# A change to a kernel

A Trainium2 kernel in Tile for eight cores. Each change is traced through the code before it is run; then its result is given, and at the end why.

## The inputs

From the reference program:

~~~python
D_MODEL = 1024
BATCH = 1
SEQ = 512
DEPTH = 1
A_HEADS = 4
A_QK_DIM = 64
A_V_DIM = 128
A_WIDTH = A_HEADS * A_V_DIM
B_WIDTH = 512
B_CONV = 3
C_HEADDIM = 64
C_WIDTH = 512
C_HEADS = C_WIDTH // C_HEADDIM
C_GROUPS = 2
C_HPG = C_HEADS // C_GROUPS
C_STATE = 128
C_CONV = 4
C_CONV_CH = C_WIDTH + 2 * C_GROUPS * C_STATE
DT_MIN = 1e-3
DT_MAX = 1e-1
D_HEADS = 4
D_HEAD_DIM = 128
D_WIDTH = D_HEADS * D_HEAD_DIM
Q_BLOCK = 128
N_BRANCH = 4
BRANCH_WIDTH = 512
CHUNK = 64
D_FF = 2816
FFN_CONV = 3
EPS = 1e-6
NEG = -1e30
SPLITS = (A_HEADS * A_QK_DIM, A_HEADS * A_QK_DIM, A_WIDTH, A_WIDTH, A_HEADS, A_HEADS,
          B_WIDTH, B_WIDTH, B_WIDTH,
          C_WIDTH, C_CONV_CH, C_HEADS,
          D_WIDTH, D_WIDTH, D_WIDTH,
          N_BRANCH * D_MODEL)
P_IN = sum(SPLITS)
SPLIT_POINTS = tuple(int(v) for v in np.cumsum(SPLITS)[:-1])
kernel_name = 'hybrid_gated_mlstm_shortconv_ssd_stickbreak'
_drawn_inputs = setup_float32
def setup_float32(seed: int = 0) -> dict:
    key = jax.random.key(0)
    ks = jax.random.split(key, 22)
    f32 = jnp.float32
    def nrm(k, shape, scale):
        return jax.random.normal(k, shape, f32) * scale
    def gain(k, shape):
        return 1.0 + 0.1 * jax.random.normal(k, shape, f32)
    dt0 = jnp.exp(jax.random.uniform(ks[9], (DEPTH, C_HEADS), f32, math.log(DT_MIN), math.log(DT_MAX)))
    return {
        'x': nrm(ks[0], (BATCH, SEQ, D_MODEL), 1.0),
        'mix_norm_g': gain(ks[1], (DEPTH, D_MODEL)),
        'w_in': nrm(ks[2], (DEPTH, D_MODEL, P_IN), D_MODEL ** -0.5),
        'a_igate_b': nrm(ks[3], (DEPTH, A_HEADS), 0.1),
        'a_fgate_b': jnp.linspace(3.0, 6.0, A_HEADS, dtype=f32)[None, :] + nrm(ks[4], (DEPTH, A_HEADS), 0.1),
        'a_norm_g': gain(ks[5], (DEPTH, A_WIDTH)),
        'b_conv_w': nrm(ks[6], (DEPTH, B_CONV, B_WIDTH), B_CONV ** -0.5),
        'c_conv_w': nrm(ks[7], (DEPTH, C_CONV, C_CONV_CH), C_CONV ** -0.5),
        'c_conv_b': nrm(ks[8], (DEPTH, C_CONV_CH), 0.02),
        'c_dt_bias': jnp.log(jnp.expm1(dt0)),
        'c_a_log': jnp.log(jax.random.uniform(ks[10], (DEPTH, C_HEADS), f32, 1.0, 16.0)),
        'c_d_skip': gain(ks[11], (DEPTH, C_HEADS)),
        'c_norm_g': gain(ks[12], (DEPTH, C_WIDTH)),
        'w_lift': nrm(ks[13], (DEPTH, N_BRANCH, BRANCH_WIDTH, D_MODEL), BRANCH_WIDTH ** -0.5),
        'w_out': nrm(ks[14], (DEPTH, D_MODEL, D_MODEL), D_MODEL ** -0.5),
        'ffn_norm_g': gain(ks[15], (DEPTH, D_MODEL)),
        'w_up': nrm(ks[16], (DEPTH, D_MODEL, 2 * D_FF), D_MODEL ** -0.5),
        'ffn_conv_w': nrm(ks[17], (DEPTH, FFN_CONV, 2 * D_FF), FFN_CONV ** -0.5),
        'ffn_conv_b': nrm(ks[18], (DEPTH, 2 * D_FF), 0.02),
        'w_down': nrm(ks[19], (DEPTH, D_FF, D_MODEL), D_FF ** -0.5),
        'final_norm_g': gain(ks[20], (D_MODEL,)),
    }
def setup_float32(seed=0):
    import zlib
    import numpy as np
    out = dict(_drawn_inputs(seed))
    spreads = {}
    factors = {'a_igate_b': 8.0, 'c_conv_b': 5.022, 'ffn_conv_b': 4.88}
    for name, (base, spread) in spreads.items():
        noise = np.random.default_rng([zlib.crc32(name.encode()), seed]).standard_normal(out[name].shape)
        drawn = base * np.exp(spread * noise) if base else spread * noise
        out[name] = jnp.asarray(drawn.astype(out[name].dtype))
    for name, factor in factors.items():
        out[name] = (out[name] * factor).astype(out[name].dtype)
    return out
def setup_inputs():
    return {k: jnp.asarray(v).astype(jnp.bfloat16) for k, v in setup_float32(0).items()}
~~~

## The kernel

This version passes the check below.

~~~python
from contextlib import ExitStack
import concourse.bass as bass
from concourse import mybir
BF = mybir.dt.bfloat16
F32 = mybir.dt.float32
AF = mybir.ActivationFunctionType
ALU = mybir.AluOpType
AX = mybir.AxisListType
ALL = [list(range(8))]
EPS = 1e-6
NEG = -1e30
OFF = [0, 512, 896, 1152]
NLE = "natural_log_exp_and_others"
SIL = "silu_and_others"
C8 = ("core_a", "core_b", "hbm")
def input_shard_spec():
    return {
        "w_lift": (None, None, None, C8),
        "w_out": (None, None, C8),
        "w_down": (None, None, C8),
    }
def kernel(tc, ins, outs):
    nc = tc.nc
    out = outs[0]
    V, S, G, T, SP = nc.vector, nc.scalar, nc.gpsimd, nc.tensor, nc.sync
    x, w_in = ins["x"][0], ins["w_in"][0]
    es = ExitStack()
    P = es.enter_context(tc.sbuf_pool(name="sb", bufs=1))
    PS = es.enter_context(tc.psum_pool(name="ps", bufs=1))
    def sb(name, shape, dt=BF, tag=None):
        return P.tile(list(shape), dt, name=name, tag=tag or name)
    turn = [0]
    held = []
    def psum(shape=(128, 512), dt=F32, hold=False):
        while any(b == turn[0] for b, _ in held):
            turn[0] = (turn[0] + 1) % 8
        bank = turn[0]
        turn[0] = (bank + 1) % 8
        t = PS.tile(list(shape), dt, name="ps", tag=f"ps{bank}")
        if hold:
            held.append((bank, t))
        return t
    def drop(*tiles):
        for t in tiles:
            held[:] = [h for h in held if h[1] is not t]
    def mm(o, l, r, start, stop):
        T.matmul(o, l, r, start=start, stop=stop, skip_group_check=True)
    def act(o, i, f, **kw):
        return S.activation(o, i, f, **kw)
    xt = [sb(f"xt{i}", (128, 1024)) for i in range(4)]
    stg1 = sb("stg1", (8, 128))
    S.dma_start(out=stg1[:], in_=ins["mix_norm_g"][0].rearrange("(k p) -> k p", p=128))
    for tb in range(4):
        SP.dma_start(out=xt[tb][:], in_=x[tb * 128 : tb * 128 + 128, :])
    def masked(name, dt, base, op, fill):
        t = sb(name, (128, 128), dt)
        G.memset(t[:], base)
        G.affine_select(
            out=t[:], in_=t[:], pattern=[[1, 128]], compare_op=op, fill=fill, base=0, channel_multiplier=-1
        )
        return t[:]
    identb = masked("identb", BF, 1.0, ALU.is_equal, 0.0)
    identf = masked("identf", F32, 1.0, ALU.is_equal, 0.0)
    triuf = masked("triuf", F32, 1.0, ALU.is_ge, 0.0)
    pid = nc.partition_id()
    eps = sb("eps", (128, 1), F32)
    V.memset(eps[:], EPS)
    mhalf = sb("mhalf", (128, 4), F32)
    V.memset(mhalf[:], -0.5)
    onesf = sb("onesf", (128, 128), F32)
    V.memset(onesf[:], 1.0)
    onesb = sb("onesb", (128, 128))
    V.memset(onesb[:], 1.0)
    negones = sb("negones", (128, 128))
    V.memset(negones[:], -1.0)
    wmt = sb("wmt", (128, 512))
    V.memset(wmt[:], 0.0)
    s1 = sb("s1", (128, 520))
    V.memset(s1[:, 512:520], 0.0)
    s2 = sb("s2", (128, 512))
    hs = sb("hs", (128, 6, 258))
    V.memset(hs[:, :, 0:2], 0.0)
    vn = sb("vn", (128, 4, 385))
    V.memset(vn[:, :, 384:385], 1.0)
    stgc = sb("stgc", (64, 128))
    V.memset(stgc[:], 0.0)
    brow = sb("brow", (1, 32))
    qscs = sb("qscs", (128, 4), F32)
    V.memset(qscs[:, 2:4], 1.0)
    V.memset(qscs[0:64, 2:3], 0.125)
    V.memset(qscs[:, 0:1], 128.0 ** -0.5)
    V.memset(qscs[:, 1:2], 1.0)
    zero = sb("zero", (128, 512), F32)
    mincl = masked("mincl", F32, 0.0, ALU.is_ge, NEG)
    negtri = masked("negtri", BF, 0.0, ALU.is_gt, -1.0)
    mstrict = masked("mstrict", BF, 0.0, ALU.is_gt, NEG)
    ident2 = masked("ident2", BF, 2.0, ALU.is_equal, 0.0)
    G.memset(zero[:], 0.0)
    def warm(n):
        ps = psum()
        for _ in range(n):
            mm(ps[:], wmt[:, 0:128], wmt[:], True, True)
    es2 = ExitStack()
    es2.enter_context(
        tc.manual_schedule(
            engines={
                mybir.EngineType.PE, mybir.EngineType.Activation, mybir.EngineType.SP,
                mybir.EngineType.DVE, mybir.EngineType.Pool,
            }
        )
    )
    S.preload_act_table_set(NLE)
    warm(4)
    pg = psum((128, 8), BF)
    T.transpose(pg[:], stg1[:], identb[0:8, 0:8])
    g1 = sb("g1", (128, 8), F32)
    V.tensor_copy(g1[:], pg[:])
    ss = sb("ss", (128, 4), F32)
    rs = sb("rs", (128, 4))
    junk = sb("junk", (128, 1024))
    xnT = sb("xnT", (128, 8, 512))
    rrow = sb("rrow", (128, 512))
    pts = [psum((128, 2, 512), BF) for _ in range(4)]
    for tb in range(4):
        for k in range(8):
            T.transpose(
                pts[k // 2][:, k % 2, tb * 128 : tb * 128 + 128], xt[tb][:, k * 128 : k * 128 + 128], identb
            )
    warm(3)
    for tb in range(4):
        act(junk[:], xt[tb][:], AF.Square, accum_out=ss[:, tb : tb + 1])
    act(ss[:], ss[:], AF.Ln, scale=1.0 / 1024, bias=eps[:])
    act(rs[:], ss[:], AF.Exp, scale=-0.5)
    for k in (0, 1, 2, 3, 4, 5):
        V.tensor_scalar(xnT[:, k, :], pts[k // 2][:, k % 2, :], g1[:, k : k + 1], None, ALU.mult)
    for k in (6, 7):
        act(xnT[:, k, :], pts[k // 2][:, k % 2, :], AF.Identity, scale=g1[:, k : k + 1])
    def bcast_row(ps, cols, nb=4, bf=True):
        for b in range(nb):
            mm(ps[:, b * 128 : b * 128 + 128], cols(b).to_broadcast([128, 128]), identb if bf else identf, True, True)
    def hi_lo(dst, ps, n, e):
        V.tensor_scalar(dst[:, 0:n], ps[:], e, None, ALU.add)
        V.scalar_tensor_tensor(dst[:, n : 2 * n], ps[:], e, dst[:, 0:n], ALU.add, ALU.subtract)
    def projT(w, order=range(8)):
        ps = psum()
        for i, k in enumerate(order):
            mm(ps[:], w[:, k, :], xnT[:, k, :], i == 0, i == 7)
        return ps
    def wcols(dst, base, n):
        SP.dma_start(out=dst, in_=w_in[:, bass.ds(base, n)].rearrange("(k p) c -> p k c", p=128))
    W = [sb(f"W{i}", (128, 8, 128)) for i in range(7)]
    wnat = sb("wnat", (128, 8, 384))
    wsm = sb("wsm", (128, 8, 8))
    wg = [sb(f"wg{i}", (128, 8, 128)) for i in range(4)]
    sg = [sb(f"sg{i}", (128, 512)) for i in range(4)]
    bsel = sb("bsel", (128, 2), F32)
    Ah = sb("Ah", (128, 8), F32)
    nat8 = sb("nat8", (128, 4, 8), F32)
    l1p8 = sb("l1p8", (128, 4, 8), F32)
    pbs = sb("pbs", (128, 32), F32)
    pcs = sb("pcs", (128, 64), F32)
    qsc = sb("qsc", (128, 2), F32)
    p2 = sb("p2", (128, 512))
    kD = sb("kD", (128, 512))
    qD = sb("qD", (128, 512))
    big1 = sb("big1", (128, 1280), F32)
    DT = sb("DT", (128, 1280))
    SM = sb("SM", (128, 1280))
    DT2 = sb("DT2", (128, 1280))
    t512 = [sb(f"t512{i}", (128, 512), F32) for i in range(4)]
    def load_gates():
        for i in (3, 1, 0, 2):
            wcols(wg[i][:], pid * 128 + (6160 + 1024 * i), 128)
    wl = sb("wl", (128, 16, 128))
    stg2 = sb("stg2", (8, 128))
    stgw = sb("stgw", (8, 352))
    xo = sb("xo", (128, 4, 128))
    wo = sb("wo", (128, 8, 128))
    wu = [sb(f"wu{hf}", (128, 8, 352)) for hf in range(2)]
    JW = [128, 128, 96]
    wd = [sb(f"wd{j}", (128, 8, 128)) for j in range(3)]
    fng = sb("fng", (128, 1), F32)
    fcw = sb("fcw", (128, 3, 8), F32)
    gfin = sb("gfin", (128, 128), F32)
    gf2 = sb("gf2", (1, 128))
    def load_later():
        for i in (3, 1, 0, 2):
            SP.dma_start(out=wl[:, 4 * i : 4 * i + 4, :], in_=ins["w_lift"][0, i].rearrange("(e p) d -> p e d", p=128))
        SP.dma_start(out=stg2[:], in_=ins["ffn_norm_g"][0].rearrange("(k p) -> k p", p=128))
        for hf in range(2):
            base = pid * 352 + 2816 * hf
            SP.dma_start(out=stgw[3 * hf : 3 * hf + 3, :], in_=ins["ffn_conv_w"][0][:, bass.ds(base, 352)])
            SP.dma_start(out=stgw[6 + hf : 7 + hf, :], in_=ins["ffn_conv_b"][0:1, bass.ds(base, 352)])
        SP.dma_start(out=gf2[:], in_=ins["final_norm_g"].rearrange("(h d) -> h d", h=1)[:, bass.ds(pid * 128, 128)])
        SP.dma_start(out=xo[:], in_=x[:, bass.ds(pid * 128, 128)].rearrange("(t p) d -> p t d", p=128))
        SP.dma_start(out=wo[:], in_=ins["w_out"][0].rearrange("(k p) d -> p k d", p=128))
    def load_wu():
        for hf in range(2):
            V.memset(wu[hf][0:1, 0, 0:2], 0.0)
            SP.dma_start(
                out=wu[hf][:],
                in_=ins["w_up"][0][:, bass.ds(pid * 352 + 2816 * hf, 352)].rearrange("(k p) c -> p k c", p=128),
            )
    def load_wd():
        wdv = ins["w_down"][0].rearrange("(r q) d -> q r d", q=352)
        for j in range(3):
            V.memset(wd[j][0:1, 0, 0:2], 0.0)
            SP.dma_start(out=wd[j][0 : JW[j], :, :], in_=wdv[j * 128 : j * 128 + JW[j], :, :])
    def params():
        pc = psum((128, 8), BF)
        T.transpose(pc[:], stg2[:], identb[0:8, 0:8])
        V.tensor_scalar(fng[:], pc[:, bass.ds(pid, 1)], 0.5, None, ALU.mult)
        pc3 = psum((128, 3, 8), BF)
        for j in range(3):
            T.transpose(pc3[0 : JW[j], j, :], stgw[:, j * 128 : j * 128 + JW[j]], identb[0:8, 0:8])
        V.tensor_copy(fcw[:, 0:2, :], pc3[:, 0:2, :])
        V.tensor_copy(fcw[0:96, 2, :], pc3[0:96, 2, :])
        pgf = psum((128, 128))
        mm(pgf[:], onesb[0:1, :], gf2[:], True, True)
        V.tensor_copy(gfin[:], pgf[:])
    def gate_part(ps, i, ks):
        for k in ks:
            mm(ps[:], wg[i][:, k, :], xnT[:, k, :], k == 0, k == 7)
    def gate_act(i, ps):
        act(sg[i][:], ps[:], AF.Tanh, scale=0.5)
    def gate(i):
        gate_act(i, projT(wg[i]))
    def nat_small():
        ps = psum((128, 4, 8))
        for tb in range(4):
            for k in range(8):
                mm(ps[:, tb, :], xnT[:, k, tb * 128 : tb * 128 + 128], wsm[:, k, :], tb == 0 and k == 0, k == 7)
        return ps
    def log1pexp(a, i):
        act(a, i, AF.Abs)
        act(a, a, AF.Exp, scale=-1.0)
        act(a, a, AF.Ln, bias=1.0)
    def cumsum_cols(po, v, n):
        mm(po[:, 0 : 4 * n], triuf, v, True, False)
        for b in range(3):
            mm(
                po[:, (b + 1) * n : 4 * n].rearrange("p (a b) -> p a b", b=n), onesf[:],
                v[:, b * n : b * n + n].unsqueeze(1).to_broadcast([128, 3 - b, n]), False, b == 2,
            )
    r2 = sb("r2", (128, 8, 512))
    r1 = sb("r1", (128, 8, 520))
    r3 = [sb(f"r3{h}", (128, 8, 256)) for h in range(2)]
    r4 = [sb(f"r4{h}", (128, 8, 260)) for h in range(2)]
    es3 = ExitStack()
    cc = es3.enter_context(
        tc.collective(
            replica_groups=ALL, shared_outs=[t[:] for t in (r2, r1, r3[0], r3[1], r4[0], r4[1])], sems=6
        )
    )
    ab = (7 - pid) // 4
    wcols(wsm[:], (pid // 4) * 3080 + 1536, 8)
    wcols(W[0][:], ab * 1032 + (pid % 4) * 128 + 3592, 128)
    wcols(W[1][:], ab * 3080 + (pid % 4) * 128 + 2056, 128)
    w2 = (pid // 2) % 2 * 128 + (pid % 2 + ab) // 2 * 64 + (pid // 4) * 4104
    wcols(W[2][:, :, 0:64], w2, 64)
    wcols(W[2][:, :, 64:128], w2 + ab * 192 + 64, 64)
    for o, n, nm in ((0, 4, "a_igate_b"), (4, 4, "a_fgate_b"), (8, 8, "c_dt_bias"), (16, 8, "c_a_log"), (24, 8, "c_d_skip")):
        SP.dma_start(out=brow[:, o : o + n], in_=ins[nm][0:1, :])
    for r, n, nm in ((0, 32, "c_conv_w"), (32, 8, "c_conv_b"), (40, 12, "b_conv_w"), (52, 4, "c_norm_g"), (56, 4, "a_norm_g")):
        v = ins[nm][0]
        v = v.rearrange("t (j p) -> (t j) p", p=128) if "conv_w" in nm else v.rearrange("(j p) -> j p", p=128)
        SP.dma_start(out=stgc[r : r + n, :], in_=v)
    ps0 = psum()
    order = (0, 1, 2, 3, 4, 6, 5, 7)
    prr = psum()
    for i, k in enumerate(order):
        mm(ps0[:], W[0][:, k, :], xnT[:, k, :], i == 0, i == 7)
        if i == 2:
            bcast_row(prr, lambda b: rs[:, b : b + 1])
    V.tensor_copy(rrow[:], prr[:])
    for k in (0, 1, 2, 3, 4, 5):
        V.tensor_tensor(xnT[:, k, :], xnT[:, k, :], rrow[:], ALU.mult)
    for k in (6, 7):
        G.tensor_tensor(xnT[:, k, :], xnT[:, k, :], rrow[:], ALU.mult)
    ps1 = projT(W[1], order)
    V.tensor_copy(
        qsc[:].unsqueeze(2), qscs[:].rearrange("p (a b) -> p a b", a=2)[:, :, bass.ds(pid // 4, 1)]
    )
    V.scalar_tensor_tensor(qD[:], ps0[:], qsc[:, 0:1], rrow[:], ALU.mult, ALU.mult)
    pb = psum((128, 32))
    mm(pb[:], onesb[0:1, :], brow[:], True, True)
    V.tensor_copy(pbs[:], pb[:])
    psm = nat_small()
    V.tensor_tensor(
        nat8[:], psm[:], pbs[:, bass.ds((pid // 4) * 8, 8)].unsqueeze(1).to_broadcast([128, 4, 8]), ALU.add
    )
    S.copy(kD[:], ps1[:])
    act(Ah[:], pbs[:, 16:24], AF.Exp)
    log1pexp(l1p8[:], nat8[:])
    pc = psum((128, 64), BF)
    T.transpose(pc[:], stgc[:], identb[0:64, 0:64])
    V.tensor_copy(pcs[:], pc[:])
    ps2 = projT(W[2])
    act(p2[:], ps2[:], AF.Identity, scale=qsc[:, 1:2])
    with tc.If(pid < 4) as cond:
        c = pid % 4
        wcols(wnat[:, :, 128:256], c * 128 + 5648, 128)
        wcols(wnat[:, :, 256:384], c * 128 + 512, 128)
        wcols(wnat[:, :, 0:128], c * 128 + 1024, 128)
        load_gates()
        load_later()
        lf = sb("lf", (128, 4), F32)
        u = sb("u", (128, 4), F32)
        Fc = sb("Fc", (128, 4), F32)
        kA = sb("kA", (64, 512))
        V.scalar_tensor_tensor(
            lf[:].unsqueeze(2), nat8[:, :, bass.ds(c + 4, 1)], 0.0, l1p8[:, :, bass.ds(c + 4, 1)], ALU.min, ALU.subtract
        )
        zt = [psum(hold=True) for _ in range(3)]
        place = [(0, 0), (1, 0), (2, 0), (1, 384)]
        for b in range(4):
            i, o = place[b]
            n = 512 - 128 * b
            mm(zt[i][:, o : o + n], kD[:, b * 128 : b * 128 + 128], qD[:, b * 128 : 512], o == 0, False)
            mm(zt[i][:, o : o + 128], identb, mstrict, False, False)
        widths = [512, 512, 256]
        pos = [0, 512, 1024]
        sp = sb("sp", (128, 1280))
        def softplus_z(i):
            q, n = pos[i], widths[i]
            V.scalar_tensor_tensor(sp[:, q : q + n], zt[i][:, 0:n], 0.0, big1[:, q : q + n], ALU.max, ALU.add)
        pvs = {}
        def nat_vo_part(tb, ks):
            if tb not in pvs:
                pvs[tb] = psum((128, 384), hold=True)
            for k in ks:
                mm(pvs[tb][:], xnT[:, k, tb * 128 : tb * 128 + 128], wnat[:, k, :], k == 0, k == 7)
        def nat_vo(tb):
            nat_vo_part(tb, range(8))
            vo_evac(tb)
        def vo_evac(tb):
            V.tensor_copy(vn[:, tb, 0:384], pvs[tb][:])
            drop(pvs[tb])
        for i in range(3):
            log1pexp(big1[:, pos[i] : pos[i] + widths[i]], zt[i][:, 0 : widths[i]])
        pF = psum((128, 4))
        cumsum_cols(pF, lf[:], 1)
        V.tensor_copy(Fc[:], pF[:])
        V.tensor_tensor(u[:].unsqueeze(2), nat8[:, :, bass.ds(c, 1)], Fc[:].unsqueeze(2), ALU.subtract)
        V.tensor_copy(kA[:], p2[64:128, :])
        nat_vo_part(0, range(0, 4))
        pu = psum()
        bcast_row(pu, lambda b: u[:, b : b + 1], bf=False)
        softplus_z(0)
        g = t512[0]
        gd = t512[1][:].rearrange("p (a b) -> p a b", a=4)
        eo = t512[2][:].rearrange("p (a b) -> p a b", a=4)
        sgo = t512[3][:].rearrange("p (a b) -> p a b", a=4)
        V.tensor_tensor_scan(g[:], zero[:], pu[:], 0.0, ALU.add, ALU.max)
        V.tensor_tensor(
            gd, g[:].rearrange("p (a b) -> p a b", a=4),
            mincl.unsqueeze(1).to_broadcast([128, 4, 128]), ALU.subtract,
        )
        softplus_z(1)
        softplus_z(2)
        for b in range(4):
            o = OFF[b]
            n = 512 - 128 * b
            if b < 3:
                act(DT2[:, o + 128 : o + n], g[:, b * 128 + 128 : 512], AF.Exp, scale=-1.0, bias=u[:, b : b + 1])
            act(DT2[:, o : o + 128], gd[:, b, :], AF.Exp, scale=-1.0, bias=u[:, b : b + 1])
        def out_gate(t):
            log1pexp(eo[:, t, :], vn[:, t, 0:128])
        nat_vo_part(0, range(4, 8))
        vo_evac(0)
        nat_vo(1)
        nat_vo(2)
        for b in (3, 2, 1, 0):
            i, o = place[b]
            n = 512 - 128 * b
            mm(zt[i][:, o : o + n], negtri, sp[:, pos[i] + o : pos[i] + o + n], False, b == 3)
            for b2 in range(b + 1, 4):
                i2, o2 = place[b2]
                n2 = 512 - 128 * b2
                d = (b2 - b) * 128
                mm(zt[i][:, o + d : o + d + n2], negones[:], sp[:, pos[i2] + o2 : pos[i2] + o2 + n2], False, b2 == 3)
        out_gate(slice(0, 3))
        for i in range(3):
            act(DT[:, pos[i] : pos[i] + widths[i]], zt[i][:, 0 : widths[i]], AF.Exp)
        gc = sb("gc", (128, 4), F32)
        for b in range(4):
            V.scalar_tensor_tensor(
                junk[:, 0:128], g[:, b * 128 : b * 128 + 128], 1.0, identf, ALU.mult, ALU.mult,
                accum_out=gc[:, b : b + 1],
            )
        em = sb("em", (128, 4), F32)
        V.tensor_tensor(em[:], gc[:], Fc[:], ALU.add)
        act(em[:], em[:], AF.Exp, scale=-1.0)
        nat_vo(3)
        for b in range(4):
            o = OFF[b]
            n = 512 - 128 * b
            ps = psum()
            mm(ps[:, 0:n], kA[:, b * 128 : b * 128 + 128], p2[0:64, b * 128 : 512], True, True)
            V.tensor_tensor(SM[:, o : o + n], ps[:, 0:n], DT2[:, o : o + n], ALU.mult)
        drop(*zt)
        out_gate(slice(3, 4))
        V.scalar_tensor_tensor(eo, vn[:, :, 0:128], 0.0, eo, ALU.min, ALU.subtract)
        pd = psum()
        for b in range(4):
            i, o = place[b]
            n = 512 - 128 * b
            mm(pd[:, b * 128 : 512], vn[:, b, 128:256], DT[:, pos[i] + o : pos[i] + o + n], b == 0, b == 3)
        pn = [psum((128, 2, 129)) for _ in range(2)]
        for tb in range(4):
            for b in range(tb + 1):
                q = OFF[b] + (tb - b) * 128
                mm(pn[tb // 2][:, tb % 2, :], SM[:, q : q + 128], vn[:, b, 256:385], b == 0, b == tb)
        V.tensor_copy(s2[:], pd[:])
        sn = sb("sn", (128, 4), F32)
        ms = sb("ms", (128, 4), F32)
        yt = sb("yt", (128, 4, 128))
        for q in range(2):
            act(ms[:, 2 * q : 2 * q + 2], pn[q][:, :, 128], AF.Abs)
        for tb in range(4):
            act(
                junk[:, 0:128], pn[tb // 2][:, tb % 2, 0:128], AF.Square, scale=128.0 ** -0.5,
                accum_out=sn[:, tb : tb + 1],
            )
        V.tensor_tensor(ms[:], ms[:], em[:], ALU.max)
        V.scalar_tensor_tensor(ms[:], ms[:], EPS, ms[:], ALU.mult, ALU.mult)
        V.tensor_tensor(ms[:], ms[:], sn[:], ALU.add)
        act(ms[:], ms[:], AF.Ln)
        act(ms[:], ms[:], AF.Exp, scale=-0.5)
        act(sgo, eo, AF.Exp)
        S.preload_act_table_set(SIL)
        psg = projT(wg[3])
        psg1 = projT(wg[1])
        for tb in range(4):
            V.scalar_tensor_tensor(
                yt[:, tb, :], pn[tb // 2][:, tb % 2, 0:128], ms[:, tb : tb + 1], sgo[:, tb, :], ALU.mult, ALU.mult
            )
        ang = sb("ang", (128, 1), F32)
        V.tensor_copy(ang[:], pcs[:, bass.ds(c + 56, 1)])
        gate_act(3, psg)
        gate_act(1, psg1)
        py = psum((128, 512), BF)
        for tb in range(4):
            T.transpose(py[:, tb * 128 : tb * 128 + 128], yt[:, tb, :], identb)
        V.tensor_scalar(s1[:, 0:512], py[:], ang[:], None, ALU.mult)
        gate(2)
    with cond.Else():
        c = pid % 4
        gr = (pid // 2) % 2
        wcols(W[3][:], gr * 128 + 4360, 128)
        wcols(W[4][:], c * 128 + 2568, 128)
        wcols(W[5][:], c * 128 + 1544, 128)
        wcols(W[6][:], c * 128 + 3080, 128)
        load_gates()
        load_later()
        dt = sb("dt", (128, 4, 2), F32)
        dA = sb("dA", (128, 4, 2), F32)
        ac = sb("ac", (128, 4, 2), F32)
        nac = sb("nac", (128, 4, 2), F32)
        zs = sb("zs", (128, 512))
        csel = sb("csel", (128, 5, 3), F32)
        bcn = sb("bcn", (128, 4), F32)
        cvc = [sb(f"cvc{j}", (128, 512)) for j in range(3)]
        cvt3 = sb("cvt3", (128, 3, 512), tag="big1")
        cvt = [cvt3[:, j : j + 1, :].rearrange("p a b -> p (a b)") for j in range(3)]
        def conv_base(j, src):
            for t, (w, bias) in ((cvc[j][:], (3, 4)), (cvt[j], (2, None))):
                G.tensor_scalar(
                    t, src[:], csel[:, w, j : j + 1], csel[:, bias, j : j + 1] if bias else 0.0, ALU.mult, ALU.add
                )
        def shift_add(dst, src, d, w=None):
            if w is None:
                V.tensor_tensor(dst[:, d:512], dst[:, d:512], src[:, 0 : 512 - d], ALU.add)
            else:
                V.scalar_tensor_tensor(dst[:, d:512], src[:, 0 : 512 - d], w, dst[:, d:512], ALU.mult, ALU.add)
        def conv_rest(j, src):
            shift_add(cvc[j], cvt[j], 1)
            shift_add(cvc[j], src, 2, csel[:, 1, j : j + 1])
            shift_add(cvc[j], src, 3, csel[:, 0, j : j + 1])
        V.scalar_tensor_tensor(
            dt[:], nat8[:, :, bass.ds(c * 2, 2)], 0.0, l1p8[:, :, bass.ds(c * 2, 2)], ALU.max, ALU.add
        )
        V.scalar_tensor_tensor(
            dA[:], dt[:], -1.0, Ah[:, bass.ds(c * 2, 2)].unsqueeze(1).to_broadcast([128, 4, 2]), ALU.mult, ALU.mult
        )
        pa = psum((128, 8))
        cumsum_cols(pa, dA[:].rearrange("p a b -> p (a b)"), 2)
        psC = psum(hold=True)
        for k in range(4):
            mm(psC[:], W[3][:, k, :], xnT[:, k, :], k == 0, False)
        ctj = pcs[:, 0:40].rearrange("p (t j) -> p t j", j=8)
        V.tensor_copy(csel[:, :, 0:1], ctj[:, :, bass.ds(c, 1)])
        V.tensor_copy(csel[:, :, 1:2], ctj[:, :, bass.ds(gr + 4, 1)])
        V.tensor_copy(csel[:, :, 2:3], ctj[:, :, bass.ds(gr + 6, 1)])
        V.tensor_copy(
            bcn[:].unsqueeze(2), pcs[:, 40:56].rearrange("p (t j) -> p t j", j=4)[:, :, bass.ds(c, 1)]
        )
        V.tensor_copy(ac[:].rearrange("p a b -> p (a b)"), pa[:])
        V.tensor_scalar(nac[:].rearrange("p a b -> p (a b)"), pa[:], -1.0, None, ALU.mult)
        conv_base(1, p2)
        conv_base(0, qD)
        L = [DT, SM]
        prs = []
        for h in range(2):
            pr = psum()
            bcast_row(pr, lambda b: ac[:, b, h : h + 1], bf=False)
            prs.append(pr)
        for k in range(4, 8):
            mm(psC[:], W[3][:, k, :], xnT[:, k, :], False, k == 7)
        p3 = sb("p3", (128, 512))
        def ad(h):
            V.tensor_tensor(
                t512[h][:].rearrange("p (a b) -> p a b", a=4), prs[h][:].rearrange("p (a b) -> p a b", a=4),
                mincl.unsqueeze(1).to_broadcast([128, 4, 128]), ALU.add,
            )
        def decay_off(h):
            for b in range(3):
                o = OFF[b]
                act(
                    L[h][:, o + 128 : o + 512 - 128 * b], prs[h][:, b * 128 + 128 : 512], AF.Exp,
                    bias=nac[:, b, h : h + 1],
                )
        def decay_diag(h):
            for b in range(4):
                act(
                    L[h][:, OFF[b] : OFF[b] + 128], t512[h][:, b * 128 : b * 128 + 128], AF.Exp,
                    bias=nac[:, b, h : h + 1],
                )
        conv_rest(1, p2)
        decay_off(0)
        decay_off(1)
        conv_rest(0, qD)
        ad(0)
        V.tensor_copy(p3[:], psC[:])
        drop(psC)
        ad(1)
        conv_base(2, p3)
        decay_diag(0)
        decay_diag(1)
        S.preload_act_table_set(SIL)
        cx = sb("cx", (128, 512))
        cv = sb("cv", (128, 512))
        psbx = projT(W[4])
        psb = psum(hold=True)
        for k in range(8):
            mm(psb[:], W[5][:, k, :], xnT[:, k, :], k == 0, k == 7)
        V.tensor_tensor(cx[:], psbx[:], kD[:], ALU.mult)
        conv_rest(2, p3)
        cw = sb("cw", (128, 512))
        G.tensor_scalar(cv[:], cx[:], bcn[:, 2:3], 0.0, ALU.mult, ALU.add)
        for d in (1, 2):
            G.tensor_scalar(cw[:], cx[:], bcn[:, 2 - d : 3 - d], 0.0, ALU.mult, ALU.add)
            G.tensor_tensor(cv[:, d:512], cv[:, d:512], cw[:, 0 : 512 - d], ALU.add)
        dsk = sb("dsk", (128, 1), F32)
        V.tensor_copy(bsel[:], pbs[:, bass.ds(c * 2 + 24, 2)])
        for h in range(2):
            V.tensor_copy(dsk[64 * h : 64 * h + 64, :], bsel[64 * h : 64 * h + 64, h : h + 1])
        psg = psum(hold=True)
        gate_part(psg, 3, range(0, 4))
        xbc = [sb(f"xbc{j}", (128, 512), tag=("xb0", "yt", "xb2")[j]) for j in range(3)]
        for j in (1, 0, 2):
            act(xbc[j][:], cvc[j][:], AF.Silu)
        CB = sb("CB", (128, 1280), tag="sp")
        for b in range(4):
            n = 512 - 128 * b
            ps = psum()
            mm(ps[:, 0:n], xbc[1][:, b * 128 : b * 128 + 128], xbc[2][:, b * 128 : 512], True, True)
            if b < 2:
                S.copy(CB[:, OFF[b] : OFF[b] + n], ps[:, 0:n])
            else:
                V.tensor_copy(CB[:, OFF[b] : OFF[b] + n], ps[:, 0:n])
        pxt = psum((128, 4, 128), BF)
        for b in range(4):
            T.transpose(pxt[:, b, :], xbc[0][:, b * 128 : b * 128 + 128], identb)
        psz = projT(W[6])
        act(zs[:], psz[:], AF.Silu)
        xdt = sb("xdt", (128, 4, 2, 64))
        for h in range(2):
            V.tensor_tensor(
                xdt[:, :, h, :], pxt[:, :, h * 64 : h * 64 + 64],
                dt[:, :, h : h + 1].to_broadcast([128, 4, 64]), ALU.mult,
            )
        V.tensor_tensor(s2[:], psb[:], cv[:], ALU.mult)
        drop(psb)
        psy = psum(hold=True)
        def ssd(h):
            V.tensor_tensor(L[h][:], L[h][:], CB[:], ALU.mult)
            for b in range(4):
                mm(
                    psy[64 * h : 64 * h + 64, b * 128 : 512], xdt[:, b, h, :],
                    L[h][:, OFF[b] : OFF[b] + 512 - 128 * b], b == 0, b == 3,
                )
        ssd(0)
        ssd(1)
        gate_part(psg, 3, range(4, 8))
        gate_act(3, psg)
        drop(psg)
        psg1 = projT(wg[1])
        yc = sb("yc", (128, 512), tag="DT2")
        yc2 = sb("yc2", (128, 512), tag="kA")
        sqc = sb("sqc", (128, 512))
        V.scalar_tensor_tensor(yc[:], xbc[0][:], dsk[:], psy[:], ALU.mult, ALU.add)
        drop(psy)
        V.tensor_tensor(yc2[:], yc[:], zs[:], ALU.mult)
        act(sqc[:], yc2[:], AF.Square, scale=512.0 ** -0.5)
        V.tensor_scalar(s1[:, 0:512], yc2[:], bcn[:, 3:4], None, ALU.mult)
        pst = psum((128, 4))
        for tb in range(4):
            mm(pst[:, tb : tb + 1], sqc[:, tb * 128 : tb * 128 + 128], onesb[:, 0:1], True, True)
        hi_lo(s1[:, 512:520], pst, 4, EPS / 4)
        gate_act(1, psg1)
        gate(2)
    def row_scale(tails, nb, nm, dt=BF):
        c4 = sb(nm, (128, nb), F32)
        o4 = sb(nm + "o", (128, nb), dt)
        V.tensor_reduce(c4[:], tails.rearrange("p r (l b) -> p b r l", l=2), axis=AX.XY, op=ALU.add)
        G.tensor_tensor(o4[:], c4[:], mhalf[:, 0:nb], ALU.pow)
        return o4
    def sq_tails(dst, src, nb):
        pst = psum((128, nb))
        for b in range(nb):
            mm(pst[:, b : b + 1], src[:, b * 128 : b * 128 + 128], onesb[:, 0:1], True, True)
        hi_lo(dst, pst, nb, EPS / 8)
    if True:
        def send(i, dst, src):
            return cc.remote_dma_broadcast_einops(dst, src, remote_sem=cc.sems[i], repeat="R p f -> S p R f")
        n1 = send(0, r2[:], s2[:])
        n2 = send(1, r1[:], s1[:])
        cc.wait_inc(cc.sems[0], n1, acquire=[r2[:]])
        cc.wait_inc(cc.sems[1], n2, acquire=[r1[:]])
        def lift(i, recv, s0, a, n):
            ps = psum((128, n))
            for e in range(4):
                mm(ps[:], wl[:, i * 4 + e, :], recv[:, s0 + e, a : a + n], e == 0, e == 3)
            return ps
        H = [slice(256 * h, 256 * h + 256) for h in range(2)]
        pr0 = sb("pr0", (128, 512))
        pr1 = sb("pr1", (128, 512))
        sgc = sb("sgc", (128, 512))
        psD = lift(3, r2, 0, 0, 512)
        psB = lift(1, r2, 4, 0, 512)
        V.scalar_tensor_tensor(pr0[:], sg[3][:], 1.0, psD[:], ALU.add, ALU.mult)
        load_wu()
        V.scalar_tensor_tensor(pr1[:], sg[1][:], 1.0, psB[:], ALU.add, ALU.mult)
        rc = row_scale(r1[:, 4:8, 512:520], 4, "rc")
        V.tensor_tensor(pr0[:], pr0[:], pr1[:], ALU.add)
        gate(0)
        prc = psum()
        bcast_row(prc, lambda b: rc[:, b : b + 1])
        V.scalar_tensor_tensor(sgc[:], sg[2][:], 1.0, prc[:], ALU.add, ALU.mult)
        mg = [sb(f"mg{h}", (128, 256)) for h in range(2)]
        for h in range(2):
            psC = lift(2, r1, 4, 256 * h, 256)
            psA = lift(0, r1, 0, 256 * h, 256)
            V.tensor_tensor(sgc[:, H[h]], psC[:], sgc[:, H[h]], ALU.mult)
            V.tensor_tensor(pr0[:, H[h]], pr0[:, H[h]], sgc[:, H[h]], ALU.add)
            V.scalar_tensor_tensor(pr1[:, H[h]], sg[0][:, H[h]], 1.0, psA[:], ALU.add, ALU.mult)
            V.tensor_tensor(mg[h][:], pr0[:, H[h]], pr1[:, H[h]], ALU.add)
        ns = [send(2 + h, r3[h][:], mg[h][:]) for h in range(2)]
        params()
        for h in range(2):
            cc.wait_inc(cc.sems[2 + h], ns[h], acquire=[r3[h][:]])
        x1s = [sb(f"x1s{h}", (128, 260)) for h in range(2)]
        x1b = [sb(f"x1b{h}", (128, 256)) for h in range(2)]
        pxs = []
        for h in range(2):
            px = psum((128, 256))
            for t in range(2):
                mm(px[:, t * 128 : t * 128 + 128], xo[:, 2 * h + t, :], ident2, t == 0, False)
            pxs.append(px)
        warm(8)
        for h in range(2):
            px = pxs[h]
            for r in range(8):
                mm(px[:], wo[:, r, :], r3[h][:, r, :], False, r == 7)
            x1q = sb(f"x1q{h}", (128, 256))
            act(x1q[:], px[:], AF.Square, scale=0.5 / 32)
            V.tensor_scalar(x1s[h][:, 0:256], px[:], fng[:], None, ALU.mult)
            sq_tails(x1s[h][:, 256:260], x1q, 2)
            act(x1b[h][:], px[:], AF.Copy, scale=0.5)
        ns = [send(4 + h, r4[h][:], x1s[h][:]) for h in range(2)]
        cc.wait_inc(cc.sems[4], ns[0], acquire=[r4[0][:]])
        rf = [row_scale(r4[0][:, :, 256:260], 2, "rf0")]
        cc.wait_inc(cc.sems[5], ns[1], acquire=[r4[1][:]])
        rf.append(row_scale(r4[1][:, :, 256:260], 2, "rf1"))
    es3.close()
    alias = {(0, 0): "r2", (0, 1): "r1", (0, 2): "r30", (1, 0): "r31", (1, 1): "ra11", (1, 2): "ra12"}
    ra = [[sb(f"ra{h}{j}", (128, 8, 256), tag=alias[h, j]) for j in range(3)] for h in range(2)]
    r6 = [sb(f"r6{h}", (128, 8, 260)) for h in range(2)]
    pieces = [(h, j) for h in range(2) for j in range(3)]
    with tc.collective(
        replica_groups=ALL, shared_outs=[ra[h][j][0 : JW[j]] for h, j in pieces] + [r6[0][:], r6[1][:]], sems=8
    ) as cc:
        def send(i, dst, src):
            return cc.remote_dma_broadcast_einops(dst, src, remote_sem=cc.sems[i], repeat="R p f -> S p R f")
        hc = sb("hc", (128, 6, 512), tag="wnat")
        ht = sb("ht", (128, 6, 512), tag="xnT")
        gs = sb("gs", (128, 3, 512))
        r4n = [sb(f"r4n{h}", (128, 8, 258), tag=f"r4n{h}") for h in range(2)]
        rrb = [sb(f"rrb{h}", (128, 256)) for h in range(2)]
        ach = [[sb(f"ac{h}{j}", (128, 256)) for j in range(3)] for h in range(2)]
        steps = [(h, j, hf) for h in range(2) for j in range(3) for hf in range(2)]
        LATE = 2
        V.memset(r4n[0][:, :, 0:2], 0.0)
        def make_rrb(h):
            pf = psum((128, 256))
            bcast_row(pf, lambda b: rf[h][:, b : b + 1], 2)
            S.copy(rrb[h][:], pf[:])
        def scale_in(h, ks):
            n = ks.stop - ks.start
            V.tensor_tensor(
                r4n[h][:, ks, 2:258], r4[h][:, ks, 0:256], rrb[h][:].unsqueeze(1).to_broadcast([128, n, 256]), ALU.mult
            )
        src = []
        def up(i):
            h, j, hf = steps[i]
            w = JW[j]
            late = i < LATE
            ps = psum((128, 256 if late else 258))
            for k in range(8):
                r = r4[0][:, k, 0:256] if late else r4n[h][:, k, :]
                mm(ps[0:w, :], wu[hf][:, k, j * 128 : j * 128 + w], r, k == 0, k == 7)
            src.append(ps)
        def taps_act(i):
            h, j, hf = steps[i]
            w, q = JW[j], hf * 3 + j
            act(
                hc[0:w, q, H[h]], src[i][0:w, 2:258], AF.Identity,
                scale=fcw[0:w, j, 3 * hf + 2 : 3 * hf + 3], bias=fcw[0:w, j, 6 + hf : 7 + hf],
            )
            if i in SPLIT:
                act(ht[0:w, q, H[h]], src[i][0:w, 1:257], AF.Identity, scale=fcw[0:w, j, 3 * hf + 1 : 3 * hf + 2])
        def tap_dve(i, t):
            h, j, hf = steps[i]
            w, q = JW[j], hf * 3 + j
            c = hc[0:w, q, H[h]]
            if t == 1 and i in SPLIT:
                V.tensor_tensor(c, c, ht[0:w, q, H[h]], ALU.add)
            else:
                V.scalar_tensor_tensor(
                    c, src[i][0:w, t : t + 256], fcw[0:w, j, 3 * hf + t : 3 * hf + t + 1], c, ALU.mult, ALU.add
                )
        def glu(h, j):
            w = JW[j]
            eng = G if h == 0 else V
            eng.tensor_tensor(ach[h][j][0:w, :], gs[0:w, j, H[h]], hc[0:w, 3 + j, H[h]], ALU.mult)
            ns.append(send(3 * h + j, ra[h][j][0:w], ach[h][j][0:w, :]))
        SPLIT = (2, 3, 4, 5, 6, 7)
        ns = []
        for i in range(15):
            if i < 12:
                up(i)
            if i == 0:
                make_rrb(0)
                scale_in(0, slice(0, 4))
                scale_in(0, slice(4, 8))
            if i == 1:
                make_rrb(1)
            if i < LATE:
                w, q = JW[0], 3 * i
                V.tensor_tensor(hs[0:w, q, 2:258], src[i][:], rrb[0][:], ALU.mult)
                src[i] = hs[:, q, :]
            if i == 1:
                V.tensor_copy(r4n[1][:, :, 0:2], r4n[0][:, :, 256:258])
                scale_in(1, slice(0, 8))
                load_wd()
            if 1 < i < 14 and steps[i - 2][2] == 0:
                h, j, hf = steps[i - 2]
                if i < 12:
                    taps_act(i)
                tap_dve(i - 2, 0)
                act(gs[0 : JW[j], j, H[h]], hc[0 : JW[j], j, H[h]], AF.Silu)
                if i < 13:
                    tap_dve(i - 1, 1)
            else:
                if i < 12:
                    taps_act(i)
                if 0 < i < 13:
                    tap_dve(i - 1, 1)
                if 1 < i < 14:
                    h, j, hf = steps[i - 2]
                    tap_dve(i - 2, 0)
                    glu(h, j)
        s6 = [sb(f"s6{h}", (128, 260)) for h in range(2)]
        pys = [psum((128, 256), hold=True) for _ in range(2)]
        for h in range(2):
            mm(pys[h][:], identb, x1b[h][:], True, False)
        def recv(i):
            h, j = pieces[i]
            cc.wait_inc(cc.sems[i], ns[i], acquire=[ra[h][j][0 : JW[j]]])
        def down(i):
            h, j = pieces[i]
            w = JW[j]
            for r in range(8):
                mm(pys[h][:], wd[j][0:w, r, :], ra[h][j][0:w, r, :], False, j == 2 and r == 7)
        def finish(h):
            yb = sb(f"yb{h}", (128, 256))
            yq = sb(f"yq{h}", (128, 256))
            V.tensor_copy(yb[:], pys[h][:])
            act(yq[:], yb[:], AF.Square, scale=1.0 / 32)
            pt = psum((128, 2, 128), BF)
            for t in range(2):
                T.transpose(pt[:, t, :], yb[:, t * 128 : t * 128 + 128], identb)
            V.tensor_tensor(
                s6[h][:, 0:256].rearrange("p (t d) -> p t d", t=2), pt[:],
                gfin[:].unsqueeze(1).to_broadcast([128, 2, 128]), ALU.mult,
            )
            sq_tails(s6[h][:, 256:260], yq, 2)
        for i in range(5):
            recv(i)
        for i in range(4):
            down(i)
        finish(0)
        nf = [send(6, r6[0][:], s6[0][:])]
        down(4)
        recv(5)
        down(5)
        finish(1)
        nf.append(send(7, r6[1][:], s6[1][:]))
        for h in range(2):
            cc.wait_inc(cc.sems[6 + h], nf[h], acquire=[r6[h][:]])
            rl = row_scale(r6[h][:, :, 256:260], 2, f"rl{h}", F32)
            for t in range(2):
                fo = sb(f"fo{h}{t}", (128, 8, 128), tag=f"xt{2 * h + t}")
                V.tensor_scalar(fo[:], r6[h][:, :, t * 128 : t * 128 + 128], rl[:, t : t + 1], None, ALU.mult)
                q = (2 * h + t) * 128
                SP.dma_start(out=out[0, q : q + 128, :].rearrange("p (r d) -> p r d", r=8), in_=fo[:])
    es2.close()
    es.close()
~~~

## The check

Each version is built for the chip and then run in the instruction-level simulator with its race detector on. The run must end, and the outputs must be finite and agree with the reference within bounds. A version can fail by a data race, a semaphore race, a deadlock, NaN or inf, wrong values, a read of memory that it has not written, or a refusal by the build. The simulator fills memory that was never written with NaN and refuses most reads of bytes that still belong to an earlier tile. Tile gives a tile its slot at its first write; tiles of one tag take their slots in the order in which the code first writes them, while other ready work may be reordered; a deadlock over slots is found when the kernel is built.

## Change 1, to the kernel above

~~~diff
--- before.py
+++ after.py
@@ -80,6 +80,8 @@
     s2 = sb("s2", (128, 512))
     hs = sb("hs", (128, 6, 258))
     V.memset(hs[:, :, 0:2], 0.0)
+    r4n = [sb(f"r4n{h}", (128, 8, 258)) for h in range(2)]
+    V.memset(r4n[0][:, :, 0:2], 0.0)
     vn = sb("vn", (128, 4, 385))
     V.memset(vn[:, :, 384:385], 1.0)
     stgc = sb("stgc", (64, 128))
@@ -138,9 +140,8 @@
     def bcast_row(ps, cols, nb=4, bf=True):
         for b in range(nb):
             mm(ps[:, b * 128 : b * 128 + 128], cols(b).to_broadcast([128, 128]), identb if bf else identf, True, True)
-    def hi_lo(dst, ps, n, e):
-        V.tensor_scalar(dst[:, 0:n], ps[:], e, None, ALU.add)
-        V.scalar_tensor_tensor(dst[:, n : 2 * n], ps[:], e, dst[:, 0:n], ALU.add, ALU.subtract)
+    def tail(dst, src, e):
+        V.tensor_scalar(dst.bitcast(F32), src, e, None, ALU.add)
     def projT(w, order=range(8)):
         ps = psum()
         for i, k in enumerate(order):
@@ -196,7 +197,7 @@
         SP.dma_start(out=wo[:], in_=ins["w_out"][0].rearrange("(k p) d -> p k d", p=128))
     def load_wu():
         for hf in range(2):
-            V.memset(wu[hf][0:1, 0, 0:2], 0.0)
+            S.copy(wu[hf][0:1, 0, 0:2], onesb[0:1, 0:2])
             SP.dma_start(
                 out=wu[hf][:],
                 in_=ins["w_up"][0][:, bass.ds(pid * 352 + 2816 * hf, 352)].rearrange("(k p) c -> p k c", p=128),
@@ -556,7 +557,7 @@
         for h in range(2):
             V.tensor_copy(dsk[64 * h : 64 * h + 64, :], bsel[64 * h : 64 * h + 64, h : h + 1])
         psg = psum(hold=True)
-        gate_part(psg, 3, range(0, 4))
+        gate_part(psg, 3, range(0, 8))
         xbc = [sb(f"xbc{j}", (128, 512), tag=("xb0", "yt", "xb2")[j]) for j in range(3)]
         for j in (1, 0, 2):
             act(xbc[j][:], cvc[j][:], AF.Silu)
@@ -592,10 +593,8 @@
                 )
         ssd(0)
         ssd(1)
-        gate_part(psg, 3, range(4, 8))
-        gate_act(3, psg)
-        drop(psg)
-        psg1 = projT(wg[1])
+        psg1 = psum(hold=True)
+        gate_part(psg1, 1, range(0, 7))
         yc = sb("yc", (128, 512), tag="DT2")
         yc2 = sb("yc2", (128, 512), tag="kA")
         sqc = sb("sqc", (128, 512))
@@ -607,20 +606,19 @@
         pst = psum((128, 4))
         for tb in range(4):
             mm(pst[:, tb : tb + 1], sqc[:, tb * 128 : tb * 128 + 128], onesb[:, 0:1], True, True)
-        hi_lo(s1[:, 512:520], pst, 4, EPS / 4)
+        tail(s1[:, 512:520], pst[:], EPS / 4)
+        gate_part(psg1, 1, range(7, 8))
+        gate_act(3, psg)
         gate_act(1, psg1)
+        drop(psg, psg1)
         gate(2)
+    load_wu()
     def row_scale(tails, nb, nm, dt=BF):
         c4 = sb(nm, (128, nb), F32)
         o4 = sb(nm + "o", (128, nb), dt)
-        V.tensor_reduce(c4[:], tails.rearrange("p r (l b) -> p b r l", l=2), axis=AX.XY, op=ALU.add)
+        V.tensor_reduce(c4[:], tails.bitcast(F32).rearrange("p r b -> p b r"), axis=AX.X, op=ALU.add)
         G.tensor_tensor(o4[:], c4[:], mhalf[:, 0:nb], ALU.pow)
         return o4
-    def sq_tails(dst, src, nb):
-        pst = psum((128, nb))
-        for b in range(nb):
-            mm(pst[:, b : b + 1], src[:, b * 128 : b * 128 + 128], onesb[:, 0:1], True, True)
-        hi_lo(dst, pst, nb, EPS / 8)
     if True:
         def send(i, dst, src):
             return cc.remote_dma_broadcast_einops(dst, src, remote_sem=cc.sems[i], repeat="R p f -> S p R f")
@@ -640,7 +638,6 @@
         psD = lift(3, r2, 0, 0, 512)
         psB = lift(1, r2, 4, 0, 512)
         V.scalar_tensor_tensor(pr0[:], sg[3][:], 1.0, psD[:], ALU.add, ALU.mult)
-        load_wu()
         V.scalar_tensor_tensor(pr1[:], sg[1][:], 1.0, psB[:], ALU.add, ALU.mult)
         rc = row_scale(r1[:, 4:8, 512:520], 4, "rc")
         V.tensor_tensor(pr0[:], pr0[:], pr1[:], ALU.add)
@@ -668,7 +665,7 @@
             for t in range(2):
                 mm(px[:, t * 128 : t * 128 + 128], xo[:, 2 * h + t, :], ident2, t == 0, False)
             pxs.append(px)
-        warm(8)
+        warm(4)
         for h in range(2):
             px = pxs[h]
             for r in range(8):
@@ -676,8 +673,12 @@
             x1q = sb(f"x1q{h}", (128, 256))
             act(x1q[:], px[:], AF.Square, scale=0.5 / 32)
             V.tensor_scalar(x1s[h][:, 0:256], px[:], fng[:], None, ALU.mult)
-            sq_tails(x1s[h][:, 256:260], x1q, 2)
+            pst = psum((128, 2))
+            for b in range(2):
+                mm(pst[:, b : b + 1], x1q[:, b * 128 : b * 128 + 128], onesb[:, 0:1], True, True)
+            tail(x1s[h][:, 256:260], pst[:], EPS / 8)
             act(x1b[h][:], px[:], AF.Copy, scale=0.5)
+        warm(4)
         ns = [send(4 + h, r4[h][:], x1s[h][:]) for h in range(2)]
         cc.wait_inc(cc.sems[4], ns[0], acquire=[r4[0][:]])
         rf = [row_scale(r4[0][:, :, 256:260], 2, "rf0")]
@@ -696,19 +697,17 @@
         hc = sb("hc", (128, 6, 512), tag="wnat")
         ht = sb("ht", (128, 6, 512), tag="xnT")
         gs = sb("gs", (128, 3, 512))
-        r4n = [sb(f"r4n{h}", (128, 8, 258), tag=f"r4n{h}") for h in range(2)]
         rrb = [sb(f"rrb{h}", (128, 256)) for h in range(2)]
         ach = [[sb(f"ac{h}{j}", (128, 256)) for j in range(3)] for h in range(2)]
         steps = [(h, j, hf) for h in range(2) for j in range(3) for hf in range(2)]
         LATE = 2
-        V.memset(r4n[0][:, :, 0:2], 0.0)
         def make_rrb(h):
             pf = psum((128, 256))
             bcast_row(pf, lambda b: rf[h][:, b : b + 1], 2)
             S.copy(rrb[h][:], pf[:])
-        def scale_in(h, ks):
+        def scale_in(h, ks, eng=V):
             n = ks.stop - ks.start
-            V.tensor_tensor(
+            eng.tensor_tensor(
                 r4n[h][:, ks, 2:258], r4[h][:, ks, 0:256], rrb[h][:].unsqueeze(1).to_broadcast([128, n, 256]), ALU.mult
             )
         src = []
@@ -745,7 +744,7 @@
             eng = G if h == 0 else V
             eng.tensor_tensor(ach[h][j][0:w, :], gs[0:w, j, H[h]], hc[0:w, 3 + j, H[h]], ALU.mult)
             ns.append(send(3 * h + j, ra[h][j][0:w], ach[h][j][0:w, :]))
-        SPLIT = (2, 3, 4, 5, 6, 7)
+        SPLIT = (2, 3, 4, 5, 6, 7, 8, 9)
         ns = []
         for i in range(15):
             if i < 12:
@@ -754,6 +753,7 @@
                 make_rrb(0)
                 scale_in(0, slice(0, 4))
                 scale_in(0, slice(4, 8))
+                load_wd()
             if i == 1:
                 make_rrb(1)
             if i < LATE:
@@ -762,8 +762,8 @@
                 src[i] = hs[:, q, :]
             if i == 1:
                 V.tensor_copy(r4n[1][:, :, 0:2], r4n[0][:, :, 256:258])
-                scale_in(1, slice(0, 8))
-                load_wd()
+                scale_in(1, slice(0, 4), G)
+                scale_in(1, slice(4, 8))
             if 1 < i < 14 and steps[i - 2][2] == 0:
                 h, j, hf = steps[i - 2]
                 if i < 12:
@@ -782,30 +782,33 @@
                     tap_dve(i - 2, 0)
                     glu(h, j)
         s6 = [sb(f"s6{h}", (128, 260)) for h in range(2)]
-        pys = [psum((128, 256), hold=True) for _ in range(2)]
+        pys = [[psum((128, 128)) for _ in range(2)] for _ in range(2)]
         for h in range(2):
-            mm(pys[h][:], identb, x1b[h][:], True, False)
+            for t in range(2):
+                mm(pys[h][t][:], x1b[h][:, t * 128 : t * 128 + 128], identb, True, False)
         def recv(i):
             h, j = pieces[i]
             cc.wait_inc(cc.sems[i], ns[i], acquire=[ra[h][j][0 : JW[j]]])
         def down(i):
             h, j = pieces[i]
             w = JW[j]
-            for r in range(8):
-                mm(pys[h][:], wd[j][0:w, r, :], ra[h][j][0:w, r, :], False, j == 2 and r == 7)
+            for t in range(2):
+                for r in range(8):
+                    mm(
+                        pys[h][t][:], ra[h][j][0:w, r, t * 128 : t * 128 + 128], wd[j][0:w, r, :],
+                        False, j == 2 and r == 7,
+                    )
         def finish(h):
-            yb = sb(f"yb{h}", (128, 256))
-            yq = sb(f"yq{h}", (128, 256))
-            V.tensor_copy(yb[:], pys[h][:])
-            act(yq[:], yb[:], AF.Square, scale=1.0 / 32)
-            pt = psum((128, 2, 128), BF)
-            for t in range(2):
-                T.transpose(pt[:, t, :], yb[:, t * 128 : t * 128 + 128], identb)
-            V.tensor_tensor(
-                s6[h][:, 0:256].rearrange("p (t d) -> p t d", t=2), pt[:],
-                gfin[:].unsqueeze(1).to_broadcast([128, 2, 128]), ALU.mult,
-            )
-            sq_tails(s6[h][:, 256:260], yq, 2)
+            s6s = sb(f"s6s{h}", (128, 2), F32)
+            def square(t):
+                act(junk[:, 0:128], pys[h][t][:], AF.Square, scale=1.0 / 32, accum_out=s6s[:, t : t + 1])
+            def gain(t):
+                V.tensor_tensor(s6[h][:, t * 128 : t * 128 + 128], pys[h][t][:], gfin[:], ALU.mult)
+            square(0)
+            gain(1)
+            square(1)
+            gain(0)
+            tail(s6[h][:, 256:260], s6s[:], EPS / 8)
         for i in range(5):
             recv(i)
         for i in range(4):
~~~

### Trace

1. Hunks in order.
- `r4n` and its two-column memset move to the head, with tags `r4n0` and `r4n1` as before.
- `hi_lo` becomes `tail`, one fp32 write through `bitcast`.
- `load_wu` touches `wu` with `S.copy` from `onesb`, and its call moves to just after the If.
- In the Else branch `psg` runs all eight k at once. `psg1` becomes a held tile filled by k 0..6 and then 7, and both are dropped after the two gate activations.
- `row_scale` reduces an fp32 view. `sq_tails` is removed and inlined for `x1q`.
- `warm(8)` is split into 4 and 4.
- `scale_in` gains an engine argument, `SPLIT` gains 8 and 9, and `load_wd` moves to trip 0.
- `pys` becomes four (128,128) tiles with operands swapped, and `finish` is rewritten around `junk`, `s6s` and `gfin`.

2. `tail` sizes. `s1[:, 512:520]` is 8 bf16, or 4 fp32, and `pst` is (128,4). `x1s[h][:, 256:260]` gives 2 fp32 against `pst` (128,2). `s6[h][:, 256:260]` gives 2 against `s6s` (128,2). Byte offsets are 1024 and 512, both multiples of 4. The SBUF page of the Trainium skill asks that an operand start at a multiple of its element size, and these do.

3. Do the readers use the same layout? `r1[:, 4:8, 512:520]` becomes (128,4,4) fp32. Its row pitch is 1040 bytes and its start is 4*1040+1024, both divisible by 4. `"p r b -> p b r"` with `AX.X` sums over r and leaves (128,4), matching `c4`. For `r4` and `r6` the pitch is 520 bytes and the offset 512, giving (128,2). The old code summed l and r; the new one sums r over whole fp32 values. The output is F32, so accumulation is not low-precision. Cores below 4 send zero bytes in the `s1` tail, which are fp32 zero, and the slice 4:8 leaves them out anyway.

4. Epsilon: `EPS / 4` is summed over four ranks and `EPS / 8` over eight, so each sum carries EPS. `row_scale` then takes the power -0.5. Values hold.

5. Could the payload trouble the finite check? The low half of an fp32 word, read as bf16, has an all-ones exponent about once in 256. The send moves `s1[:]`, `x1s` and `s6` as bf16 of one dtype, so there is no cast, and no compute engine reads the tail columns as bf16: `lift` reads 0:512, `up` and `scale_in` read `r4[..., 0:256]`, and the final scale reads 0:256. Only an inspection of DMA payloads by dtype would object. No printed line shows one, so this stays a residual risk.

6. `load_wu`: `S.copy(wu[hf][0:1, 0, 0:2], onesb[0:1, 0:2])` writes two elements, then SP's DMA writes the whole tile. Tile orders the overlapping writes, so the ones are overwritten. `onesb` is set in the head. `wu` has its own tags and its first reader is `up(0)`, much later. A copy needs no special table, since the ScalarE page puts copy in every set.

7. Else banks. `psb` is held, then `psg`. The four CB tiles, `pxt` and `psz` take turns over the six other banks, then `psy` and `psg1` are held. Before `psy`, `drop(psb)` has run, so at most three are held together: `psg`, `psy`, `psg1`. Does any new allocation wait for a reader written later? The earlier occupants of the reused banks are CB products, `pxt`, `psz` or `psb`. Their readers (`CB` copies, `xdt`, `zs`, `s2`) all stand before `psy`. `pst` then gets a bank outside `psg` and `psg1`. No cycle.

8. Groups: `gate_part(psg, 3, range(0, 8))` starts at k=0 and stops at k=7. For `psg1`, k 0..6 open it, `pst` starts in a different bank, then `range(7, 8)` adds with stop true. A start clears bits only in its own bank, by the PSUM page, so the partial sum survives. `gate_act(3)` and `gate_act(1)` precede `drop`, and `gate(2)` draws a bank afterwards. `sg[3]` and `sg[1]` are complete before `pr0` and `pr1`.

9. `x1` section: `pxs` take banks b and b+1, warm b+2, the two `pst` b+3 and b+4, the last warm b+5. No `px` bank is reused before `act(x1b...)`. The two columns of `pst` each start with `True`; the second clears bits but not data, and nothing accumulates there.

10. `r4n`: columns 0:2 of `r4n[0]` are zeroed in the head, and columns 2:258 come from two `scale_in` calls at i=0. `up(2)` is the first reader and uses all 258. For `r4n[1]`, the V copy fills 0:2, G fills k 0..3 and V fills k 4..7 at i=1. The first reader is `up(6)`. G's operands `r4[1]`, `rrb[1]` and `r4n[1]` are all in SBUF, which is legal for GpSimd. `rrb[1]` is written by `make_rrb(1)` earlier in the same trip. G's next work is a `glu` from step 0/1, at i=3, which nothing above waits upon in reverse.

11. SPLIT at 8 and 9: `steps[8]` is (1,1,0), w=128, q=1; `steps[9]` is (1,1,1), q=4. `taps_act(8)` writes `ht[0:128, 1, 256:512]` from columns 1:257, and `tap_dve(8, 1)` reads that at i=9. `taps_act(9)` is at i=9, and `tap_dve(9, 1)` at i=10. At the last trips i=12..14 steps 10 and 11 use the fused form. Every `ht` region read has been written.

12. `load_wd` at i=0: V memsets two elements per tile, SP loads `JW[j]` partitions, and `down` reads `wd[j][0:w]`. Only the time moves.

13. `pys` shapes: lhsT `x1b[h][:, t*128:...]` is [d,tokens], and `identb` on the right gives tokens × d. In `down`, lhsT is [w,128 tokens] and rhs `wd[j][0:w, r, :]` is [w,128 d]: the same orientation. Each tile has its own bank, one start and adds after it.
Unheld tiles are a question: does any `psum()` follow? `finish` no longer calls it, nor does `row_scale`, so the four banks stay theirs. Their former occupants are the `up(4)` to `up(7)` tiles, eight draws back, whose taps ended by i=9.
`down(0..2)` completes h=0 with stop at j=2 before `finish(0)`, and `down(4)`, `down(5)` complete h=1.

14. `finish`: `square(0)` on S and `gain(1)` on V use different banks; the second pair swaps. ACT and DVE on one bank would collide by the PSUM page, yet Tile serializes same-tile accesses by two engines. `gain` has one PSUM input and `gfin`, whose rows carry gain along d, as tokens × d needs. `accum_out` sums over d per token with 1/1024 and fills both columns of `s6s` before `tail`. `junk` is an existing tile with its own tag, large enough. Dropping `yb` and `yq` shrinks SBUF use.

15. Names: `hi_lo` and `sq_tails` have no remaining callers. `tail`, `s6s` and `pst` are defined before use.

16. Weighing: banks, shapes, first writes and order all close. The riskiest new access is the fp32 view of the bf16 tail sent across cores, closed by `tails.bitcast(F32).rearrange("p r b -> p b r")`, which reads the words back as written. What is left is a refusal of the view or a payload check, neither shown in the lines. The forecast is a pass.

Verdict before the run: it passes the check (chance of passing: 77 in 100).

### Result

The version produced NaN or inf.

~~~text
concourse.bass_interp.WorkerFailure: Worker process crashed during simulation: 7 (exit code 1)
Worker 7 raised bass_rust.NonfiniteError: s1_138 has 5 nan elements, 0.007512019230769231%
~~~

## Trying a fix

Step 5 already found this fault. 5 of 128*520 = 66560 bf16 elements of s1 is the reported 0.0075 percent, the whole s1[:] that send(1) reads. The x1s and s6 tails share the slip. tail must write finite bf16 pairs, and row_scale must sum them.

~~~diff
--- before.py
+++ after.py
@@ -142,5 +142,7 @@
             mm(ps[:, b * 128 : b * 128 + 128], cols(b).to_broadcast([128, 128]), identb if bf else identf, True, True)
     def tail(dst, src, e):
-        V.tensor_scalar(dst.bitcast(F32), src, e, None, ALU.add)
+        n = src.shape[1]
+        V.tensor_scalar(dst[:, 0:n], src, e, None, ALU.add)
+        V.scalar_tensor_tensor(dst[:, n : 2 * n], src, e, dst[:, 0:n], ALU.add, ALU.subtract)
     def projT(w, order=range(8)):
         ps = psum()
@@ -617,5 +619,5 @@
         c4 = sb(nm, (128, nb), F32)
         o4 = sb(nm + "o", (128, nb), dt)
-        V.tensor_reduce(c4[:], tails.bitcast(F32).rearrange("p r b -> p b r"), axis=AX.X, op=ALU.add)
+        V.tensor_reduce(c4[:], tails.rearrange("p r (l b) -> p b r l", l=2), axis=AX.XY, op=ALU.add)
         G.tensor_tensor(o4[:], c4[:], mhalf[:, 0:nb], ALU.pow)
         return o4
~~~

Each tail is now a rounded bf16 value and its bf16 remainder, both finite, in the same 8 or 4 columns, and row_scale adds both parts over the four or eight ranks it sums. All three senders and every reader go through these two helpers. No tile or bank is added. The new operand is s6s in SBUF, which the same instructions accept. The remaining risk is a second fault in the later hunks, such as the four pys tiles, that this stop hid. Chance of passing: 88 in 100.

The patched version passed the check.

The pass confirms that the fp32 tails were the fault, and the patched version was not run on a chip. The patch cures it but gives up the single fp32 write and some precision in all three tails. No run tested a hunk alone. "the whole s1[:] that send(1) reads": the message names no instruction, so that reader is likely, not shown. "All three senders" is too wide: on the If cores the `s1` tail is the zeros of `V.memset(s1[:, 512:520], 0.0)`, which are finite but written outside the helpers.

## Why change 1 failed

The deciding rule is what the message shows: the simulator tests `s1` for non-finite values as a tile of bf16 elements, whatever dtype wrote the bytes. A finite fp32 word does not guarantee two finite bf16 halves.

Before the change, `hi_lo` protected these columns. It wrote two separately rounded bf16 numbers, and `row_scale` summed both.

On a chip only the checker objects: source and destination are both bf16, the skill's DMA page ties a cast to differing dtypes, and `row_scale` reads the bytes back as fp32.

The trace in hindsight. Step 5 had the mechanism and the once-in-256 rate, then left it as "a residual risk" because "No printed line shows one". It discounted a test of the sent payload without any evidence against one, though the same step notes that the sends move these tiles as bf16.

The rate was never multiplied out. Four Else cores hold 512 words each in `s1`, and eight cores hold 512 each in `x1s` and in `s6`: 10,240 words, about 40 non-finite slots if the low bits are random. Once such slots are tested, a clean run was very improbable.

Step 16 calls the risk closed by `tails.bitcast(F32).rearrange("p r b -> p b r")`, but that line protects only the receiver's reading. Step 3's layout arithmetic holds. Step 10 misnames the first reader of `r4n[0]`: the copy `V.tensor_copy(r4n[1][:, :, 0:2], r4n[0][:, :, 256:258])` at i=1 reads it before `up(2)`. This is harmless, since `scale_in` wrote those columns at i=0. Step 11 places the last taps one trip late: those of steps 10 and 11 run at i=11 to 13, and i=14 runs none, which is harmless too. The patched version leaves everything outside `tail` and `row_scale` as it was and passes, so no second fault was hidden from this check.

To carry over. When a change stores fp32 words in a bf16 tile through `bitcast`, list every access that still names the tile as bf16, sends included. Then multiply the number of words by 1/256 before calling a non-finite half unlikely.
